# A change to a kernel

A Trainium2 kernel in Tile. Each change is traced through the code before it is run; then its result is given, and at the end why.

## The inputs

From the reference program:

~~~python
D_MODEL = 2048
BATCH = 1
SEQ = 256
DEPTH = 2
MIX_WIDTH = 2048
CONV_WIDTH = 1024
CONV_KERNEL = 31
MOBA_HEADS = 8
MOBA_HEAD_DIM = 128
MOBA_WIDTH = MOBA_HEADS * MOBA_HEAD_DIM
MOBA_BLOCK = 256
MOBA_TOPK = 3
MOBA_QCHUNK = 32
EVEN_IN = 3 * CONV_WIDTH + 4 * MOBA_WIDTH
DSA_HEADS = 16
DSA_HEAD_DIM = 128
DSA_WIDTH = DSA_HEADS * DSA_HEAD_DIM
Q_LORA = 512
KV_LORA = 256
IDX_HEADS = 16
IDX_DIM = 64
DSA_TOPK_MAX = 256
DSA_QCHUNK = 128
ODD_IN = Q_LORA + KV_LORA + IDX_DIM + IDX_HEADS + DSA_WIDTH
N_EVEN = (DEPTH + 1) // 2
N_ODD = DEPTH // 2
EPS = 1e-6
DEPTH_2 = 1
CHUNK = 64
GDN_HEAD_DIM = 128
GDN_WIDTH = D_MODEL // 2
GDN_HEADS = GDN_WIDTH // GDN_HEAD_DIM
SC_WIDTH = D_MODEL - GDN_WIDTH
GDN_CONV = 4
SC_CONV = 3
FFN_CONV = 3
N_MEM = 256
XATTN_HEADS = 4
XATTN_HEAD_DIM = D_MODEL // XATTN_HEADS
D_FF = ((8 * D_MODEL // 3 + 255) // 256) * 256
N_MIX_IN = 4 * GDN_WIDTH + 2 * GDN_HEADS + 3 * SC_WIDTH
_drawn_inputs = setup_inputs
def setup_inputs(seed=0):
    out = dict(first_inputs(seed))
    for name, value in second_inputs(seed + 1).items():
        if name != "x":
            out[name + "_2"] = value
    return out
def setup_inputs(seed=0):
    import zlib
    import numpy as np
    out = dict(_drawn_inputs(seed))
    spreads = {}
    factors = {'even_norm': 7.387,
     'even_b_glu': 8.0,
     'even_b_dw': 5.939,
     'even_conv_ln_g': 8.0,
     'even_conv_ln_b': 8.0,
     'even_b_pw': 6.928,
     'odd_norm': 4.069,
     'odd_q_norm': 5.566,
     'odd_kv_norm': 8.0,
     'odd_ik_ln_g': 5.506,
     'odd_ik_ln_b': 6.53,
     'mix_norm_2': 3.703,
     'gdn_out_norm_2': 34.821,
     'xattn_norm_2': 8.0,
     'mem_norm_2': 8.0,
     'ffn_norm_2': 21.149,
     'final_norm_2': 7.853}
    for name, (base, spread) in spreads.items():
        noise = np.random.default_rng([zlib.crc32(name.encode()), seed]).standard_normal(out[name].shape)
        drawn = base * np.exp(spread * noise) if base else spread * noise
        out[name] = jnp.asarray(drawn.astype(out[name].dtype))
    for name, factor in factors.items():
        out[name] = (out[name] * factor).astype(out[name].dtype)
    return out
~~~

## The kernel

This version passes the check below. Parts that the changes do not touch are left out, as marked.

~~~python
from collections import deque
from contextlib import ExitStack
import numpy as np
import concourse.bass as bass
from concourse import mybir
F32 = mybir.dt.float32
F32R = mybir.dt.float32r
AF = mybir.ActivationFunctionType
OP = mybir.AluOpType
AX = mybir.AxisListType
P = 128
T = 256
# ... lines 13 to 23 left out
VOFF = {}
# ... lines 25 to 29 left out
def masks():
    i = np.arange(P)
    same = lambda b: (i[:, None] // b) == (i[None, :] // b)
    row, col = i[:, None], i[None, :]
    causal = np.where(col <= row, 0.0, NEG)
    causal384 = np.concatenate([causal, np.zeros((P, P)), causal], 1)
    utri = (row <= col).astype(np.float64)
    mincl = np.where(row <= col, 0.0, NEG)
    up = []
    for b in (16, 32, 64):
        up.append((same(2 * b) & ((row // b) % 2 == 0) & ((col // b) % 2 == 1)).astype(np.float64))
    c0 = np.concatenate([np.eye(P), causal384], 1).astype(np.float32)
    c1 = np.concatenate([utri, np.ones((P, P)), mincl, same(16).astype(np.float64)] + up, 1).astype(np.float32)
    return c0, c1
def units(w):
    k, m = w.shape
# ... lines 46 to 51 stand in the diff
        w.reshape(k // (P * nk), nk, P, m // 512, 512).transpose(3, 0, 2, 1, 4).reshape(-1, P, nk * 512))
def cols(v):
    return v.reshape(-1, P).T
def feature_major(a):
    return np.ascontiguousarray(a.T.reshape(-1, P, a.shape[0]).transpose(1, 0, 2))
def layout(i):
    even_in = i["even_w_in"][0]
    odd_in = i["odd_w_in"][0]
    odd_in = np.concatenate([odd_in[:, :848], np.zeros((2048, 48), np.float32), odd_in[:, 848:]], 1)
    mix_in = i["w_mix_in_2"][0]
    mix_in = np.concatenate(
        [mix_in[:, :4096], mix_in[:, 4112:], mix_in[:, 4096:4112], np.zeros((2048, 112), np.float32)], 1)
    def late_first(w):
        return np.concatenate([w[1024:], w[:1024]], 0)
    def last_last(w):
        return np.concatenate([w[1024:1920], w[:1024], w[1920:]], 0)
    qb = units(i["odd_w_qb"][0]).reshape(8, 2, 4, P, P)
    uk = np.stack([units(i["odd_w_uk"][0, h].T) for h in range(16)]).reshape(8, 2, 2, P, P)
    uv = i["odd_w_uv"][0].reshape(8, 2, 2, P, P).transpose(0, 2, 1, 3, 4).reshape(8, 4, P, P)
    heads = np.concatenate([uv, np.concatenate([qb, uk], 2).reshape(8, 12, P, P)], 1)
    taps = lambda w: w.T.reshape(-1, P, w.shape[0]).transpose(1, 0, 2).reshape(P, -1)
    v = {
# ... lines 74 to 77 left out
        "ik_g": np.concatenate([i["odd_ik_ln_g"][0]] * 2)[:, None],
        "ik_b": np.concatenate([i["odd_ik_ln_b"][0]] * 2)[:, None],
# ... lines 80 to 82 left out
        "a_log": np.broadcast_to(i["gdn_a_log_2"][0], (P, 8)),
        "dt_bias": np.broadcast_to(i["gdn_dt_bias_2"][0], (P, 8)),
# ... lines 85 to 87 left out
    c0, c1 = masks()
    return {
        "x": feature_major(i["x"][0]), "mem": feature_major(i["mem_2"][0]),
        "vec": np.ascontiguousarray(np.concatenate([v[n] for n, _ in VEC], 1)),
# ... lines 92 to 103 stand in the diff
class XT:
    def __init__(self, ap=None):
        self.ap, self.done = ap, set()
    def parts(self, i):
        return self.ap[:, i, :T], self.ap[:, i, T:]
class Program:
    AHEAD = 3
    RAW = 5
    CONV = 1.45
    def __init__(self, nc, tc, ctx, d, out):
        self.nc, self.tc, self.ctx, self.d, self.out = nc, tc, ctx, d, out
        pool = lambda name, bufs=1, **k: ctx.enter_context(tc.tile_pool(name=name, bufs=bufs, **k))
        self.const = pool("const")
        self.ring = pool("ring")
        self.big = pool("big")
        self.tmp = pool("tmp")
        self.psum = pool("psum", space=bass.MemoryType.PSUM)
        self.tasks, self.bg, self.credit, self.rate = [], deque(), 0.0, 0
        self.evs, self.r_ok, self.one = [], True, False
# ... lines 123 to 126 left out
    def name(self, s):
        self.n += 1
        return f"{s}_{self.n}"
    def t(self, pool, tag, shape, bufs=1, dt=F32):
        return pool.tile(list(shape), dt, tag=tag, name=self.name(tag), bufs=bufs)
    def ps(self, tag="sd", bufs=4):
        return self.psum.tile([P, 512], F32, tag=tag, name=self.name(tag), bufs=bufs)
    def v(self, name, i=0, n=1):
        o, _ = VOFF[name]
# ... lines 136 to 143 left out
    def split_hi(self):
        hi = self.t(self.ring, "hi", (P, 1024), bufs=self.AHEAD + 2, dt=F32R)
        self.nc.scalar.activation(hi, self.raws[len(self.high)], AF.Copy)
        self.high.append(hi)
    def split(self):
# ... lines 149 to 151 left out
        lo = self.t(self.ring, "lo", (P, 1024), bufs=self.AHEAD + 1, dt=F32R)
        self.nc.vector.tensor_sub(lo, self.raws.pop(n), self.high[n].bitcast(F32))
        self.half.append((self.high[n], lo))
        self.load()
    def unit(self, width=1):
        n, o = divmod(self.uo, 8)
        last = len(self.plan)
        while len(self.half) < min(n + 1 + self.AHEAD, last):
            self.split()
        if o >= 4 and len(self.high) < min(n + 2 + self.AHEAD, last):
            self.split_hi()
        self.uo += width
        hi, lo = self.half[n]
        if n:
            self.half[n - 1] = self.high[n - 1] = None
        s = slice(o * P, (o + width) * P)
        return hi[:, s], lo[:, s]
    def sub(self):
        for e in list(self.evs):
            if (self.r_ok or not e[1]) and next(e[0], True):
                self.evs.remove(e)
        self.credit = self.credit + self.rate if self.bg else 0.0
        while self.bg and self.credit >= 1:
            self.credit -= 1
            g = self.bg.popleft()
            if next(g, True) is None:
                self.bg.insert(min(1, len(self.bg)), g)
        for g in list(self.tasks):
            if next(g, True):
                self.tasks.remove(g)
    @staticmethod
    def pause(n):
        for _ in range(n):
            yield
# ... lines 186 to 191 stand in the diff
        ps = self.ps("mm", 3)
        if one:
            ps = ps[:, :T]
        def high(i, hi):
            if one:
                mm(ps, hi, xt.parts(i)[0], start=i == 0, stop=False)
                mm(ps, hi, xt.parts(i)[1], start=False, stop=False)
            else:
                mm(ps, hi, xt.ap[:, i, :], start=i == 0, stop=False)
        def low(i, lo):
            mm(ps[:, :T], lo, xt.parts(i)[0], start=False, stop=i == nk - 1)
        for i in range(0, nk, 2):
            pair = range(i, min(i + 2, nk))
            w = []
            for j in pair:
                self.until(lambda: j in xt.done)
                w.append(self.unit())
                high(j, w[-1][0])
            for j, (_, lo) in zip(pair, w):
                low(j, lo)
            if (i + 2) % every == 0 and i + 2 < nk:
                self.sub()
        self.evs.append((ev(ps), r))
        self.sub()
    def wide(self, xt, nk, width, ev, ts=(0, 1), bank=("mm", 3)):
        mm = self.nc.tensor.matmul
        n = width * P
        def step(ps, t, k, hi, lo):
            a, b = (xt.ap[:, k, o + t * P:o + (t + 1) * P] for o in (0, T))
            mm(ps[:, :n], a, hi, start=k == 0, stop=False)
            mm(ps[:, :n], b, hi, start=False, stop=False)
            mm(ps[:, :n], a, lo, start=False, stop=k == nk - 1)
        if nk * width <= 8:
            w = []
            for k in range(nk):
                self.until(lambda: k in xt.done)
                w.append(self.unit(width))
            for t in range(2):
                ps = self.ps("o", 1) if t else self.ps("mm", 3)
                for k in range(nk):
                    step(ps, t, k, *w[k])
                ev(t, ps)
        else:
            ps = {t: self.ps(*bank) for t in ts}
            for k in range(nk):
                self.until(lambda: k in xt.done)
                hi, lo = self.unit(width)
                for t in ts:
                    step(ps[t], t, k, hi, lo)
                if k < nk - 1:
                    self.sub()
            for t in ts:
                ev(t, ps[t])
        self.sub()
    def merge(self, ps, out=None, r=False):
# ... lines 247 to 264 left out
    def hilo(self, xt, k, y):
        h = xt.ap[:, k, :T]
        self.nc.scalar.activation(h, y, AF.Copy)
        yield
        self.nc.vector.tensor_sub(xt.ap[:, k, T:], y, h.bitcast(F32))
# ... lines 270 to 280 stand in the diff
        self.acc = [self.t(self.tmp, f"acc{j}", (P, T), 1) for j in range(n)]
        self.summed = 0
    def fin_x(self, m, ps, xt, gain, scales=(None,)):
        nc = self.nc
        x = self.x[:, m, :]
        nc.vector.tensor_add(x, ps[:, :T], x)
        nc.vector.tensor_add(x, ps[:, T:], x)
        yield
        if xt is not None:
            h = xt.ap[:, m, :T]
            nc.scalar.activation(h, x, AF.Copy, scale=gain)
        sq = []
        for j, s in enumerate(scales):
            sq.append(self.acc[j] if m == 0 else self.t(self.tmp, f"sq{j}", (P, T), 1))
            nc.scalar.activation(sq[j], x, AF.Square, **({} if s is None else {"scale": s}))
        yield
        if xt is not None:
            nc.vector.scalar_tensor_tensor(xt.ap[:, m, T:], x, gain, h.bitcast(F32), op0=OP.mult, op1=OP.subtract)
            xt.done.add(m)
        if m:
            for a, q in zip(self.acc, sq):
                nc.vector.tensor_add(a, a, q)
        self.summed += 1
    def rsqrt_mean(self, out, ps, n):
        self.nc.vector.tensor_scalar(out, ps, 1.0 / n, EPS, op0=OP.mult, op1=OP.add)
        self.power(out, out)
    def make_r(self):
        nc = self.nc
        self.r_ok = False
# ... lines 310 to 319 stand in the diff
            self.bcast_row(ps, c[:, 2 + t:3 + t], t)
        self.r = self.t(self.tmp, "r", (P, T), 2)
        nc.scalar.activation(self.r, ps[:, :T], AF.Copy)
        self.r_ok = True
    def make_r2(self):
        nc = self.nc
        self.r_ok = False
# ... lines 327 to 338 stand in the diff
        self.rsqrt_mean(c[:, 4:6], c[:, 0:2], 2048)
        yield
        nc.vector.tensor_mul(c[:, 4:6], c[:, 4:6], c[:, 2:4])
        yield
        ps = self.ps()
# ... lines 344 to 352 left out
        for m in range(16):
            yield
            x = self.x[:, m, :]
            nc.vector.scalar_tensor_tensor(x, x, self.v("final_norm", m), r1, op0=OP.mult, op1=OP.mult)
    def attn_head(self, pool, qt, kt, vt, mask, scales, done):
        nc = self.nc
        mm = nc.tensor.matmul
        ps = self.ps()
        mm(ps[:, 0:P], qt[:, 0:P], kt[:, 0:P], start=True, stop=True)
        mm(ps[:, P:384], qt[:, P:T], kt, start=True, stop=True)
        s = self.t(pool, "s", (P, 384), 2)
        c = self.t(pool, "sc", (P, 8), 2)
        halves = (slice(0, P), slice(P, 384))
        for t, h in enumerate(halves):
            nc.vector.scalar_tensor_tensor(s[:, h], ps[:, h], scales[t], mask[:, h], op0=OP.mult, op1=OP.add)
        for t, h in enumerate(halves):
            nc.vector.tensor_reduce(c[:, t:t + 1], s[:, h], axis=AX.X, op=OP.max, negate=True)
        yield
        for t, h in enumerate(halves):
# ... lines 372 to 374 left out
        for t, h in enumerate(halves):
            nc.vector.tensor_scalar(s[:, h], s[:, h], c[:, 4 + t:5 + t], None, op0=OP.mult)
        yield from self.pause(3)
        ps = self.ps()
        for j in range(3):
# ... lines 380 to 386 stand in the diff
        yield from done(ps)
    def setup(self):
        nc = self.nc
        self.x = self.big.tile([P, 16, T], F32, tag="x", name="x")
# ... lines 391 to 399 stand in the diff
        x, dx = self.x, self.d["x"]
        part = lambda a, n: (x[:, a:a + n, :], dx[:, a:a + n, :])
        nc.sync.dma_start(self.vec[:, :16], self.d["vec"][:, :16])
# ... lines 403 to 413 left out
        nc.sync.dma_start(c0, self.d["c0"])
    def new_xt(self, pool=None, tag="xt", n=16, bufs=2):
        return XT(self.t(pool or self.big, tag, (P, n, 2 * T), bufs, F32R))
    def square_sum(self, acc, x, scratch):
        nc = self.nc
        sq = scratch.ap[:, 0:8, :].bitcast(F32).rearrange("p m (h t) -> p (m h) t", h=2)
        for j in range(4):
            yield from self.pause(3)
# ... lines 422 to 427 left out
        nc.vector.tensor_add(acc, sq[:, 0, :], sq[:, 1, :])
    def first_xt(self):
        nc = self.nc
        xt = self.new_xt()
        self.start_norm()
        for j in range(4):
            for m in range(4 * j, 4 * j + 4):
                g = self.v("even_norm", m)
                nc.scalar.activation(xt.ap[:, m, :T], self.x[:, m, :], AF.Copy, scale=g)
                nc.vector.scalar_tensor_tensor(xt.ap[:, m, T:], self.x[:, m, :], g, xt.ap[:, m, :T].bitcast(F32),
                                               op0=OP.mult, op1=OP.subtract)
                xt.done.add(m)
# ... lines 440 to 447 left out
    def even(self, xt):
        nc = self.nc
        with self.tc.tile_pool(name="even", bufs=1) as pool:
            u = self.t(pool, "u", (P, 8, T + 30))
            nc.gpsimd.memset(u[:, :, 0:30], 0.0)
            y = [self.t(pool, "y", (P, 4, T), 3) for _ in range(2)]
            sga = self.t(pool, "sga", (P, 8, T))
            val = self.t(pool, "val", (P, 2, 1024))
            yt = self.new_xt()
            w = lambda i, j: self.v("w_dw", i * 31 + j)
            convs = [0]
            def conv(i):
                a = y[i // 4][:, i % 4, :]
                nc.vector.tensor_scalar(a, u[:, i, 0:T], w(i, 0), self.v("b_dw", i), op0=OP.mult, op1=OP.add)
                yield
                for j in range(1, 31):
                    nc.vector.scalar_tensor_tensor(a, u[:, i, j:j + T], w(i, j), a, op0=OP.mult, op1=OP.add)
# ... lines 465 to 472 left out
            def ev_val(i, ps):
# ... lines 474 to 476 left out
                nc.vector.scalar_tensor_tensor(u[:, i, 30:], z, self.v("b_glu", i), sg.pop(i), op0=OP.add, op1=OP.mult)
                self.bg.append(conv(i))
# ... lines 479 to 483 left out
            def ln():
# ... lines 485 to 487 left out
                def total(a, b):
                    yield
                    nc.vector.tensor_add(u[:, 0:4, 0:T], a, b)
                    nc.vector.tensor_add(u[:, 0:2, 0:T], u[:, 0:2, 0:T], u[:, 2:4, 0:T])
# ... lines 492 to 501 stand in the diff
                    self.bcast_row(ps, c[:, t:t + 1], t)
                for j in range(4):
                    a = y[j // 2][:, 2 * (j % 2):2 * (j % 2) + 2, :]
                    nc.vector.tensor_sub(a, a, ps[:, None, :T].to_broadcast([P, 2, T]))
                for j in range(2):
# ... lines 507 to 515 stand in the diff
                for t in range(2):
                    self.bcast_row(ps, c[:, 4 + t:5 + t], t)
                for j in range(4):
# ... lines 519 to 526 left out
                lo = []
                xp.parts = lambda i: (hi[:, i, :], lo[i // 4][:, i % 4, :])
# ... lines 529 to 531 left out
                for j in range(2):
                    lo.append(self.t(pool, "y", (P, 4, T), 3, F32R))
                    nc.vector.tensor_sub(lo[j], y[j], hi[:, 4 * j:4 * j + 4, :].bitcast(F32))
                    xp.done.update(range(4 * j, 4 * j + 4))
# ... lines 536 to 541 left out
            def ev_bg(h, ps):
# ... lines 543 to 546 left out
                self.tasks.append(head(h, g))
            def head(h, g):
                q, k = (hd.pop((h, w)) for w in ("q", "k"))
                def done(ps):
# ... lines 551 to 553 left out
                    yield from self.hilo(yt, h, o)
# ... lines 555 to 564 left out
            for i in range(8):
                self.mtile(xt, 16, lambda ps: ev_gt(i, ps), True)
                self.mtile(xt, 16, lambda ps: ev_val(i, ps), True)
            rs = self.t(pool, "rs", (P, 2))
            nc.vector.tensor_scalar(rs, self.rc[:, 2:4], 128.0 ** -0.5, None, op0=OP.mult)
            rs = [rs[:, 0:1], rs[:, 1:2]]
            rv = [self.rc[:, 2 + t:3 + t] for t in range(2)]
            self.tasks.append(ln())
# ... lines 573 to 575 left out
            for i in range(8):
                self.mtile(xt, 16, lambda ps: ev_gate(i, ps), True)
            for h in range(8):
                if h > 2:
                    self.mtile(xt, 16, lambda ps: ev_q(h, ps))
                self.mtile(xt, 16, lambda ps: ev_k(h, ps), True)
                self.mtile(xt, 16, lambda ps: ev_bg(h, ps), True)
            self.one = True
            for i in range(8):
                self.mtile(xp, 8, lambda ps: ev_pw(i, ps))
            self.one = False
            return self.out_proj(yt, "odd_norm")
    def odd(self, xt, gain):
        nc = self.nc
        mm = nc.tensor.matmul
        with self.tc.tile_pool(name="odd", bufs=1) as pool:
            yt = self.new_xt()
            cq = [self.t(pool, "sg", (P, T), 12) for _ in range(4)]
            ckv = [self.t(pool, "sg", (P, T), 12) for _ in range(2)]
# ... lines 595 to 602 left out
            def norm(src, n, dst, gain, acc):
                for j in range(n):
                    sq = acc if j == 0 else self.t(self.tmp, "sq0", (P, T), 1)
                    nc.scalar.activation(sq, src[j], AF.Square)
# ... lines 607 to 616 stand in the diff
                for t in range(2):
                    self.bcast_row(ps, c[:, 2 + t:3 + t], t)
                for j in range(n):
                    nc.vector.scalar_tensor_tensor(src[j], src[j], self.v(gain, j), ps[:, :T],
                                                   op0=OP.mult, op1=OP.mult)
# ... lines 622 to 624 left out
            def ev_cq(m, ps):
                yield from self.merge(ps, out=cq[m], r=True)
                if m == 3:
                    self.tasks.append(norm(cq, 4, cqx, "q_norm", self.t(pool, "s", (P, T), 2)))
            def ev_ckv(m, ps):
                yield from self.merge(ps, out=ckv[m], r=True)
                if m == 1:
                    self.tasks.append(norm(ckv, 2, ckx, "kv_norm", self.t(pool, "s", (P, T), 2)))
            def ev_ik(ps):
                z = yield from self.merge(ps, out=self.t(pool, "pt", (P, T), 2), r=True)
                self.tasks.append(ik_norm(z))
            def ik_norm(z):
                yield
                ps = self.ps()
                for t in range(2):
                    nc.tensor.transpose(ps[:, t * P:(t + 1) * P], z[:, t * P:(t + 1) * P], self.ident)
# ... lines 641 to 645 left out
                nc.vector.tensor_scalar(iw, a[:, :, 64:80], (16 * 64) ** -0.5, None, op0=OP.mult)
                nc.vector.tensor_reduce(c[:, 0:2], a[:, :, 0:64], axis=AX.X, op=OP.add)
                nc.vector.tensor_scalar(c[:, 0:2], c[:, 0:2], 1.0 / 64, None, op0=OP.mult)
# ... lines 649 to 654 left out
                self.rsqrt_mean(c[:, 4:6], c[:, 2:4], 64)
# ... lines 656 to 675 left out
            def gates(*hs):
                for h in hs:
                    self.mtile(xt, 16, lambda ps: ev_gate(h, ps), True)
# ... lines 679 to 682 left out
            def index(j, iq):
# ... lines 684 to 700 left out
                if j == 7:
                    self.bg.append(topk())
            def topk():
                c = self.t(pool, "top", (P, 16))
                nc.vector.scalar_tensor_tensor(score, self.causal, LOW / NEG, score, op0=OP.mult, op1=OP.add)
                for _ in range(8):
# ... lines 707 to 711 left out
                nc.vector.tensor_scalar(mask, score, 2 * LOW, NEG, op0=OP.is_gt, op1=OP.mult)
                nc.vector.tensor_add(mask, mask, self.causal)
                ok.add("mask")
# ... lines 715 to 717 left out
            def head(h, e, v):
                for _ in range(2 + 2 * e):
                    yield
                q, k = hd.pop((h, "q")), hd.pop((h, "k"))
                def done(ps):
# ... lines 723 to 725 left out
                    nc.vector.scalar_tensor_tensor(o, ps[:, :T], 0.5, sg.pop(h), op0=OP.mult, op1=OP.mult)
                    yield
                    yield from self.hilo(yt, h, o)
                vs = [v[:, t, e * P:(e + 1) * P] for t in range(2)]
                yield from self.attn_head(pool, q, k, vs, mask, (128.0 ** -0.5,) * 2, done)
            for m in range(4):
                self.mtile(xt, 16, lambda ps: ev_cq(m, ps), True)
            for m in range(2):
                self.mtile(xt, 16, lambda ps: ev_ckv(m, ps), True)
            self.mtile(xt, 16, ev_ik, True)
            self.rate = 1
            gates(0, 1, 2)
            for j in range(8):
                self.until(lambda: "ik" in ok and scored[0] >= j - 2)
# ... lines 740 to 746 stand in the diff
                self.wide(ckx, 2, 2, lambda t, ps: nc.scalar.activation(v[:, t, :], ps[:, :T], AF.Copy))
                self.one = True
                for h in (2 * j, 2 * j + 1):
                    self.mtile(cqx, 4, lambda ps: ev_q(h, "q", ps))
                    self.mtile(ckx, 2, lambda ps: ev_q(h, "k", ps))
# ... lines 752 to 759 stand in the diff
        mm = nc.tensor.matmul
        with self.tc.tile_pool(name="mix", bufs=1) as pool:
            c1 = self.t(pool, "c1", (P, 7 * P))
            nc.sync.dma_start(c1, self.d["c1"])
            utri, every, mincl, near = (c1[:, P * j:P * (j + 1)] for j in range(4))
            up = c1[:, 4 * P:].rearrange("p (l c) -> p l c", l=3)
            dram = self.ctx.enter_context(self.tc.tile_pool(name="blocks", bufs=2, space=bass.MemoryType.DRAM))
            yt = self.new_xt()
# ... lines 768 to 774 left out
            def ev_ba(ps):
                z = yield from self.merge(ps, out=self.t(pool, "og", (P, T)), r=True)
                self.tasks.append(gates(z))
            def gates(z):
                yield
                ps = self.ps()
                for t in range(2):
                    nc.tensor.transpose(ps[:, t * P:(t + 1) * P], z[:, t * P:(t + 1) * P], self.ident)
                ab = self.t(pool, "ab", (P, 2, 16))
                e = self.t(pool, "gtmp", (P, 4, 16))
                e0, e1, e2, e3 = (e[:, j, :].rearrange("p (t h) -> p t h", t=2) for j in range(4))
                for t in range(2):
                    nc.vector.tensor_copy(ab[:, t, :], ps[:, t * P:t * P + 16])
                    nc.vector.tensor_add(e1[:, t, :], ab[:, t, 8:16], self.v("dt_bias", 0, 8))
                yield
                nc.scalar.activation(e0, ab[:, :, 0:8], AF.Exp, scale=-1.0)
                nc.scalar.activation(e3[:, 0, :], self.v("a_log", 0, 8), AF.Exp)
                nc.vector.scalar_tensor_tensor(e2, e1, -1.0, e1, op0=OP.mult, op1=OP.max)
                yield
                nc.scalar.activation(e2, e2, AF.Exp, scale=-1.0)
                nc.scalar.activation(e2, e2, AF.Ln, bias=1.0)
                nc.vector.tensor_scalar(e0, e0, 1.0, None, op0=OP.add)
                nc.vector.reciprocal(beta, e0)
                yield
                nc.vector.scalar_tensor_tensor(e1, e1, 0.0, e2, op0=OP.max, op1=OP.add)
                for t in range(2):
                    nc.vector.scalar_tensor_tensor(gcol[:, t, :], e1[:, t, :], -1.0, e3[:, 0, :],
                                                   op0=OP.mult, op1=OP.mult)
                yield from self.pause(3)
                ps = self.ps()
                g = gcol.rearrange("p t h -> p (t h)")
                mm(ps[:, 0:16], utri, g, start=True, stop=True)
                mm(ps[:, 16:32], every, g, start=True, stop=True)
                nc.vector.tensor_copy(gate[:, 1, :], ps[:, 0:16])
                nc.vector.tensor_sub(gate[:, 2, :], ps[:, 16:32], gate[:, 1, :])
                yield
                ok.append(True)
            state, ok = {}, []
            def causal_conv(z, w, n, y):
                nc.scalar.activation(y, z[:, 3:], AF.Copy, scale=w(n - 1))
                yield
                for j in range(n - 2, -1, -1):
                    o = 3 - (n - 1 - j)
                    nc.vector.scalar_tensor_tensor(y, z[:, o:o + T], w(j), y, op0=OP.mult, op1=OP.add)
# ... lines 819 to 822 left out
            def ev_qkv(h, e, ps):
# ... lines 824 to 831 left out
                qk, vf, _ = state[h]
                nc.scalar.activation((qk[:, :T], qk[:, T:], vf)[e], y, AF.Silu)
                if e == 2:
                    self.tasks.append(head(h))
# ... lines 836 to 838 left out
                g = self.t(pool, "sz", (P, T), 4)
                nc.scalar.activation(g, z, AF.Silu)
                state[h][2] = g
# ... lines 842 to 848 stand in the diff
                qk, vf, _ = state[h]
                wide = [slice(T + t * P, T + (t + 1) * P) for t in range(2)]
                c = self.t(pool, "hc", (P, 24), 5)
                pt, pq = self.ps(), self.ps()
                for t in range(2):
                    nc.tensor.transpose(pt[:, halves[t]], qk[:, wide[t]], self.ident)
                    nc.tensor.transpose(pq[:, halves[t]], qk[:, halves[t]], self.ident)
                for t in range(2):
                    nc.tensor.transpose(pt[:, wide[t]], vf[:, halves[t]], self.ident)
# ... lines 858 to 861 left out
                nc.vector.tensor_scalar(c[:, 0:4], c[:, 0:4], EPS, None, op0=OP.add)
# ... lines 863 to 869 left out
                for t in range(2):
                    nc.vector.scalar_tensor_tensor(ends[:, t, :], pg[:, halves[t]], gcum[:, t, h:h + 1], mincl,
                                                   op0=OP.subtract, op1=OP.add)
# ... lines 873 to 876 left out
                nc.vector.tensor_mul(c[:, 8:10], c[:, 8:10], beta[:, :, h])
                nc.vector.tensor_mul(c[:, 10:12], c[:, 2:4], c[:, 6:8])
                nc.vector.tensor_scalar(c[:, 14:16], c[:, 4:6], P ** -0.5, None, op0=OP.mult)
# ... lines 880 to 886 stand in the diff
                    pk = self.ps()
                    n = 2 * T - t * T
                    mm(pk[:, :n], qk[:, wide[t]], both[:, :, t * P:], start=True, stop=True)
                    nc.vector.scalar_tensor_tensor(
# ... lines 891 to 893 left out
                        op0=OP.mult, op1=OP.mult)
# ... lines 895 to 899 left out
                if x == 0:
                    first[h // 2] = self.t(pool, "first", (P, 4, 16), 2)
                nc.vector.tensor_reduce(first[h // 2][:, 2 * x:2 * x + 2, :],
                                        tmp.rearrange("p t (g i) -> p t i g", i=16), axis=AX.X, op=OP.add)
                state[h] += [m, vb, c, kk]
                if x == 1:
                    self.tasks.append(invert(h // 2))
                    for j in (h - 1, h):
                        self.tasks.append(solve(j))
            def invert(n):
# ... lines 910 to 912 left out
                w, xt_ = (self.t(pool, f"blk{j}", (32, T), 1) for j in range(2))
# ... lines 914 to 916 left out
                nc.gpsimd.dma_start(a.rearrange("x p i -> p x i"), first.pop(n))
                nc.gpsimd.dma_start(w, rows(a))
                yield from self.pause(5)
# ... lines 920 to 934 left out
            def solve(h):
# ... lines 936 to 997 left out
                mm(po[:, P:T], m[:, P:T], out[0], start=True, stop=False)
                mm(po[:, P:T], m[:, 512:512 + P], out[1], start=False, stop=True)
                lanes[lane] = True
                held.remove(h)
                for t, s in enumerate(halves):
# ... lines 1003 to 1007 left out
                nc.vector.tensor_scalar(c[:, 16:18], c[:, 16:18], 1.0 / P, EPS, op0=OP.mult, op1=OP.add)
# ... lines 1009 to 1013 left out
                for t, s in enumerate(halves):
                    nc.scalar.activation(og[:, s], po[:, s], AF.Copy, scale=c[:, 20 + t:21 + t])
                yield from self.pause(3)
                ps = self.ps()
                for s in halves:
                    nc.tensor.transpose(ps[:, s], og[:, s], self.ident)
                y = og
                nc.vector.scalar_tensor_tensor(y, ps[:, :T], self.v("out_norm"), state.pop(h)[2],
                                               op0=OP.mult, op1=OP.mult)
                busy["o"] = False
                yield
                yield from self.hilo(yt, 7 + h, y)
            sc = {}
            def ev_sc(i, e, ps):
                if e == 0:
                    sc[i] = yield from self.merge(ps, out=self.t(pool, "scc", (P, T), 1), r=True)
                elif e == 1:
                    z = padded()
                    y = yield from self.merge(ps, r=True)
                    while i not in sc:
                        yield
                    nc.vector.tensor_mul(z[:, 3:], y, sc[i])
                    yield
                    sc[i] = self.t(pool, "scy", (P, T), 1)
                    yield from causal_conv(z, lambda j: self.v("sc_conv", i * 3 + j), 3, sc[i])
                else:
                    z = yield from self.merge(ps, r=True)
                    yield
                    yield
                    nc.vector.tensor_mul(z, z, sc.pop(i))
                    yield
                    yield from self.hilo(yt, i if i < 7 else 15, z)
            self.mtile(xt, 16, ev_ba, True)
            for kind, i in self.mix_order():
                if kind == "h":
                    for e in range(3):
                        self.mtile(xt, 16, lambda ps: ev_qkv(i, e, ps), True)
                elif kind == "z":
                    self.mtile(xt, 16, lambda ps: ev_z(i, ps), True)
                else:
                    for e in range(3):
                        self.mtile(xt, 16, lambda ps: ev_sc(i, e, ps), True)
            return self.out_proj(yt, "xattn_norm")
    @staticmethod
# ... lines 1058 to 1063 left out
    def cross(self, xt):
        nc = self.nc
        mm = nc.tensor.matmul
        scale = 512.0 ** -0.5
        with self.tc.tile_pool(name="cross", bufs=1) as pool:
# ... lines 1069 to 1072 left out
            q = self.t(pool, "q", (P, 16, T))
            ready = []
            def mem_norm():
# ... lines 1076 to 1085 stand in the diff
                for t in range(2):
                    self.bcast_row(ps, c[:, 2 + t:3 + t], t)
                r = self.t(pool, "macc", (P, T), 2)
                nc.vector.tensor_copy(r, ps[:, :T])
                for m in range(16):
                    nc.vector.scalar_tensor_tensor(mem[:, m, :], mem[:, m, :], self.v("mem_norm", m), r,
                                                   op0=OP.mult, op1=OP.mult)
# ... lines 1093 to 1095 left out
            self.tasks.append(mem_norm())
            def ev_q(m, ps):
                yield from self.merge(ps, out=q[:, m, :], r=True)
            for m in range(16):
                self.mtile(xt, 16, lambda ps: ev_q(m, ps), True)
            yt = self.new_xt()
            val, probs = [], {}
            def weigh(h, kt):
                yield from self.pause(2)
                ps = self.ps()
                for t in range(2):
                    for j in range(4):
                        mm(ps[:, t * T:(t + 1) * T], q[:, 4 * h + j, t * P:(t + 1) * P], kt[:, j, :],
# ... lines 1109 to 1111 left out
                nc.vector.tensor_reduce(c[:, 0:2], ps.rearrange("p (t k) -> p t k", t=2), axis=AX.X, op=OP.max)
                nc.vector.tensor_scalar(c[:, 0:2], c[:, 0:2], -scale, None, op0=OP.mult)
# ... lines 1114 to 1118 left out
                for t in range(2):
                    nc.vector.tensor_scalar(p[:, t, :], p[:, t, :], c[:, 4 + t:5 + t], None, op0=OP.mult)
                yield from self.pause(2)
                ps = self.ps()
                for k in range(2):
                    for t in range(2):
                        nc.tensor.transpose(ps[:, k * T + t * P:k * T + (t + 1) * P], p[:, t, k * P:(k + 1) * P], self.ident)
# ... lines 1126 to 1155 left out
    def ffn(self, xt):
        nc = self.nc
        with self.tc.tile_pool(name="ffn", bufs=1) as pool:
# ... lines 1159 to 1186 left out
            def turn():
# ... lines 1188 to 1190 left out
                for g in range(4):
                    for t in range(2):
                        yield from self.pause(3)
                        ps = self.ps()
                        for j in range(4):
                            nc.tensor.transpose(ps[:, j * P:(j + 1) * P], self.x[:, 4 * g + j, t * P:(t + 1) * P],
                                                self.ident)
                        nc.scalar.activation(y[:, t, group(g)], ps, AF.Copy)
            def add(t, g, ps, last):
# ... lines 1200 to 1208 left out
            def leave(t):
                s = c[:, 8 + t:9 + t]
                nc.vector.tensor_reduce(s, c[:, 4 * t:4 * t + 4], axis=AX.X, op=OP.add)
                self.rsqrt_mean(s, s, 2048)
                yield
                for g in range(4):
# ... lines 1215 to 1217 left out
                    else:
                        nc.vector.tensor_scalar(a, a, s, None, op0=OP.mult)
                    (nc.sync if t else nc.gpsimd).dma_start(self.out[:, t, group(g)], a)
            self.tasks.append(turn())
            for half in range(2):
                hid = self.new_xt(pool, "hid", 22, 1)
                for k in range(22):
                    for e in range(2):
                        self.mtile(xt, 16, lambda ps: ev_up(half * 22 + k, e, hid, k, ps), True)
                for g, ts in [(g, (0, 1)) for g in range(4 - half)] + [(3, (0,)), (3, (1,))][:2 * half]:
                    self.wide(hid, 22, 4, lambda t, ps: self.evs.append((add(t, g, ps, half), False)), ts, ("sd", 4))
            self.until(lambda: not self.evs)
# ... lines 1230 to 1239 stand in the diff
        blk = lambda n, *bs: plan.extend((n, 2 * b + h) for b in bs for h in range(2))
        blk("even_in", 24, 25, 26)
        for i in range(8):
            blk("even_in", 8 + i, i)
        blk("even_v", *range(8))
        blk("even_in", *range(16, 24))
        for h in range(8):
            blk("even_in", *(24 + h,)[h < 3:], 32 + h, 40 + h)
        blk("even_pw", *range(4))
# ... lines 1249 to 1259 stand in the diff
            if kind == "h":
                blk("mix_in", i, 8 + i, 16 + i)
            elif kind == "z":
                blk("mix_in", 24 + i)
            else:
                blk("mix_in", 40 + i, 48 + i, 32 + i)
        blk("mix_out", *range(16))
        blk("xq", *range(16))
        blk("xk", *range(16))
        blk("xv", *range(16))
        blk("xo", *range(16))
        for half in range(2):
            for k in range(22):
                blk("up", half * 22 + k, 44 + half * 22 + k)
# ... lines 1274 to 1276 left out
        xt = self.first_xt()
        xt = self.even(xt)
        self.tasks.append(self.make_r())
        gain = self.t(self.const, "g12", (P, 16))
        self.nc.vector.tensor_mul(gain, self.v("final_norm", 0, 16), self.v("mix_norm", 0, 16))
        xt = self.odd(xt, gain)
        self.tasks.append(self.make_r2())
        xt = self.mix(xt)
        self.tasks.append(self.make_r())
        xt = self.cross(xt)
        self.tasks.append(self.make_r())
# ... lines 1288 to 1303 left out
~~~

## The check

Each version is built for the chip and then run in the instruction-level simulator with its race detector on. The run must end, and the outputs must be finite and agree with the reference within bounds. A version can fail by a data race, a semaphore race, a deadlock, NaN or inf, wrong values, a read of memory that it has not written, or a refusal by the build. The simulator fills memory that was never written with NaN and refuses most reads of bytes that still belong to an earlier tile. Tile gives a tile its slot at its first write; tiles of one tag take their slots in the order in which the code first writes them, while other ready work may be reordered; a deadlock over slots is found when the kernel is built. The race detector takes semaphore waits and drains, with what follows from them, as order. Queue order serves between TensorE's matmuls and transposes, except in the row-tile case below; on another engine it does not order a compute instruction's write after an earlier compute instruction's read, whatever the distance. It also counts as data races, when nothing orders them, two engines on one PSUM bank and 32-partition quadrant, reads included; two matmuls from different row tiles of one tiling mode into one bank and quadrant; and two Pool instructions in which different Q7 cores both read or both write the same 16 partitions, the cores being counted from each operand's start partition. A wait on an engine's compute instruction covers its earlier compute instructions. Most reads of SBUF or PSUM bytes last written under another tensor's name are refused, padding included.

## Change 1, to the kernel above

~~~diff
--- before.py
+++ after.py
@@ -46,6 +46,10 @@
     return w.reshape(k // P, P, m // P, P).transpose(2, 0, 1, 3).reshape(-1, P, P)
 def pack(u, n=UNITS):
     return np.ascontiguousarray(u.reshape(-1, n, P, P).transpose(0, 2, 1, 3).reshape(-1, P, n * P))
+def pack_out(w):
+    u = units(w).reshape(16, 16, P, P)
+    first = np.concatenate([u[0, :14], u[1, :14], u[0, 14:], u[1, 14:]])
+    return pack(np.concatenate([first, u[2:].reshape(-1, P, P)]))
 def pack_wide(w, nk=2):
     k, m = w.shape
     return np.ascontiguousarray(
@@ -92,12 +96,12 @@
         "c0": c0, "c1": c1,
         "even_in": pack(units(np.concatenate([even_in[:, :5120], even_in[:, 6144:]], 1))),
         "even_v": pack_wide(even_in[:, 5120:6144]), "even_pw": pack(units(i["even_w_pw"][0])),
-        "even_out": pack(units(late_first(i["even_w_out"][0]))),
+        "even_out": pack_out(late_first(i["even_w_out"][0])),
         "odd_in": pack(units(odd_in)), "odd_iq": pack(units(i["odd_w_iq"][0])),
-        "odd_heads": pack(heads.reshape(-1, P, P)), "odd_out": pack(units(i["odd_w_out"][0])),
-        "mix_in": pack(units(mix_in)), "mix_out": pack(units(last_last(i["w_mix_out_2"][0]))),
+        "odd_heads": pack(heads.reshape(-1, P, P)), "odd_out": pack_out(i["odd_w_out"][0]),
+        "mix_in": pack(units(mix_in)), "mix_out": pack_out(last_last(i["w_mix_out_2"][0])),
         "xq": pack(units(i["w_xq_2"][0])), "xk": pack(units(i["w_xk_2"][0])), "xv": pack_wide(i["w_xv_2"][0]),
-        "xo": pack(units(i["w_xo_2"][0])), "up": pack(units(i["w_ffn_up_2"][0])),
+        "xo": pack_out(i["w_xo_2"][0]), "up": pack(units(i["w_ffn_up_2"][0])),
         "down": np.concatenate([pack_wide(w) for w in np.split(i["w_ffn_down_2"][0], 2)]),
         "gain2": np.ascontiguousarray(np.broadcast_to(i["final_norm_2"], (P, 2048))),
     }
@@ -186,6 +190,23 @@
     def until(self, ready):
         while not ready():
             self.sub()
+    def mpair(self, xt, nk, evs):
+        mm = self.nc.tensor.matmul
+        ps = [self.ps("mm", 3) for _ in evs]
+        for ks in (range(nk - 2), range(nk - 2, nk)):
+            for p, ev in zip(ps, evs):
+                for i in ks[::2]:
+                    w = []
+                    for j in (i, i + 1):
+                        self.until(lambda: j in xt.done)
+                        w.append(self.unit())
+                        mm(p, w[-1][0], xt.ap[:, j, :], start=j == 0, stop=False)
+                    for j, (_, lo) in zip((i, i + 1), w):
+                        mm(p[:, :T], lo, xt.parts(j)[0], start=False, stop=j == nk - 1)
+                    self.sub()
+                if ks[-1] == nk - 1:
+                    self.evs.append((ev(p), False))
+                    self.sub()
     def mtile(self, xt, nk, ev, r=False, every=4):
         mm = self.nc.tensor.matmul
         one = self.one
@@ -270,11 +291,13 @@
         xt.done.add(k)
     def bcast_row(self, out, col, t):
         self.nc.tensor.transpose(out[:, t * P:(t + 1) * P], col.to_broadcast([P, P]), self.ident)
-    def col_sums(self, out, c0, tiles):
-        for t in range(2):
-            for j, a in enumerate(tiles):
-                self.nc.tensor.matmul(out[:, c0 + t:c0 + t + 1], a[:, t * P:(t + 1) * P], self.ones,
-                                      start=j == 0, stop=j == len(tiles) - 1)
+    def sums(self, out, tiles):
+        ps = self.ps()
+        n = 2 * len(tiles)
+        for j, a in enumerate(tiles):
+            for t in range(2):
+                self.nc.tensor.transpose(ps[:, (2 * j + t) * P:(2 * j + t + 1) * P], a[:, t * P:(t + 1) * P], self.ident)
+        self.nc.vector.tensor_reduce(out, ps[:, :n * P].rearrange("p (j f) -> p j f", j=n), axis=AX.X, op=OP.add)
     def power(self, out, a):
         self.nc.gpsimd.tensor_tensor(out=out, in0=a, in1=self.mhalf[:, :a.shape[-1]], op=OP.pow)
     def start_norm(self, n=1):
@@ -310,10 +333,9 @@
         while self.summed < 16:
             yield
         yield from self.pause(2)
-        ps = self.ps()
-        self.col_sums(ps, 0, self.acc[:1])
         c = self.rc = self.t(self.tmp, "rc", (P, 8), 3)
-        self.rsqrt_mean(c[:, 2:4], ps[:, 0:2], 2048)
+        self.sums(c[:, 0:2], self.acc[:1])
+        self.rsqrt_mean(c[:, 2:4], c[:, 0:2], 2048)
         yield from self.pause(3)
         ps = self.ps()
         for t in range(2):
@@ -327,12 +349,9 @@
         while self.summed < 16:
             yield
         yield from self.pause(2)
-        ps = self.ps()
-        self.col_sums(ps, 0, self.acc[:1])
-        self.col_sums(ps, 2, self.acc[1:])
         c = self.t(self.tmp, "rc", (P, 8), 3)
-        nc.vector.tensor_copy(c[:, 6:8], ps[:, 2:4])
-        self.rsqrt_mean(c[:, 2:4], ps[:, 0:2], 2048)
+        self.sums(c[:, 4:8], self.acc)
+        self.rsqrt_mean(c[:, 2:4], c[:, 4:6], 2048)
         yield
         nc.vector.tensor_mul(c[:, 0:2], c[:, 2:4], c[:, 2:4])
         nc.vector.tensor_mul(c[:, 0:2], c[:, 0:2], c[:, 6:8])
@@ -380,7 +399,7 @@
             nc.tensor.transpose(ps[:, j * P:(j + 1) * P], s[:, j * P:(j + 1) * P], self.ident)
         pt = self.t(pool, "pt", (P, 384), 2)
         nc.scalar.activation(pt, ps[:, :384], AF.Copy)
-        yield from self.pause(2)
+        yield from self.pause(3)
         ps = self.ps()
         mm(ps[:, :T], vt[0], pt[:, :T], start=True, stop=False)
         mm(ps[:, P:T], vt[1], pt[:, T:], start=False, stop=True)
@@ -391,9 +410,7 @@
         self.vec = self.const.tile([P, NVEC], F32, name="vec")
         c0 = self.const.tile([P, 512], F32, name="c0")
         self.ident, self.causal = c0[:, :P], c0[:, P:]
-        self.ones = self.const.tile([P, 1], F32, name="ones")
         self.mhalf = self.const.tile([P, 8], F32, name="mhalf")
-        nc.gpsimd.memset(self.ones, 1.0)
         nc.gpsimd.memset(self.mhalf, -0.5)
         warm = self.t(self.tmp, "rc", (P, 8), 3)
         nc.scalar.activation(warm, self.mhalf, AF.Copy)
@@ -492,10 +509,9 @@
                     nc.vector.tensor_add(u[:, 4, 0:T], u[:, 0, 0:T], u[:, 1, 0:T])
                     yield from self.pause(4)
                 yield from total(*y)
-                ps = self.ps()
-                self.col_sums(ps, 0, [u[:, 4, 0:T]])
                 c = self.t(pool, "lnc", (P, 8), 1)
-                nc.vector.tensor_scalar(c[:, 0:2], ps[:, 0:2], 1.0 / 1024, None, op0=OP.mult)
+                self.sums(c[:, 0:2], [u[:, 4, 0:T]])
+                nc.vector.tensor_scalar(c[:, 0:2], c[:, 0:2], 1.0 / 1024, None, op0=OP.mult)
                 yield
                 ps = self.ps()
                 for t in range(2):
@@ -507,9 +523,8 @@
                     yield
                     nc.scalar.activation(u[:, 4 * j:4 * j + 4, 0:T], y[j], AF.Square)
                 yield from total(u[:, 0:4, 0:T], u[:, 4:8, 0:T])
-                ps = self.ps()
-                self.col_sums(ps, 0, [u[:, 4, 0:T]])
-                self.rsqrt_mean(c[:, 4:6], ps[:, 0:2], 1024)
+                self.sums(c[:, 2:4], [u[:, 4, 0:T]])
+                self.rsqrt_mean(c[:, 4:6], c[:, 2:4], 1024)
                 yield
                 yield
                 ps = self.ps()
@@ -607,10 +622,9 @@
                     if j:
                         nc.vector.tensor_add(acc, acc, sq)
                 yield from self.pause(3)
-                ps = self.ps()
-                self.col_sums(ps, 0, [acc])
                 c = self.t(self.tmp, "rc", (P, 8), 3)
-                self.rsqrt_mean(c[:, 2:4], ps[:, 0:2], n * P)
+                self.sums(c[:, 0:2], [acc])
+                self.rsqrt_mean(c[:, 2:4], c[:, 0:2], n * P)
                 yield
                 yield
                 ps = self.ps()
@@ -740,7 +754,7 @@
                 self.one = True
                 self.mtile(cqx, 4, lambda ps: ev_iq(j, ps))
                 self.one = False
-            gates(3, 4, 5, 6)
+            gates(3, 4, 5, 6, 7)
             self.until(lambda: "mask" in ok)
             for j in range(8):
                 v = self.t(pool, "v", (P, 2, T), 2)
@@ -752,8 +766,7 @@
                 self.one = False
                 for e in range(2):
                     self.tasks.append(head(2 * j + e, e, v))
-                gates(7 + j)
-            gates(15)
+                gates(8 + j)
             return self.out_proj(yt, None, gain, lambda m: self.v("final_norm", m))
     def mix(self, xt):
         nc = self.nc
@@ -842,7 +855,7 @@
             held, solved, lanes, busy = set(), set(), [True, True], {"o": False}
             first, inverse = {}, {}
             def head(h):
-                yield from self.pause(4)
+                yield from self.pause(5)
                 while not ok or len(held) == 4:
                     yield
                 held.add(h)
@@ -880,7 +893,7 @@
                 vb = self.t(pool, "vb", (P, T), 4)
                 for t in range(2):
                     nc.vector.tensor_scalar(vb[:, halves[t]], pt[:, wide[t]], c[:, 10 + t:11 + t], None, op0=OP.mult)
-                yield from self.pause(2)
+                yield from self.pause(3)
                 both = qk.rearrange("p (w t) -> p w t", w=2)
                 m = self.t(pool, "m", (P, 6 * P), 4)
                 for t in range(2):
@@ -1076,10 +1089,9 @@
                 acc = self.t(pool, "macc", (P, T), 2)
                 yield from self.square_sum(acc, mem, self.new_xt())
                 yield from self.pause(4)
-                ps = self.ps()
-                self.col_sums(ps, 0, [acc])
                 c = self.t(self.tmp, "rc", (P, 8), 3)
-                self.rsqrt_mean(c[:, 2:4], ps[:, 0:2], 2048)
+                self.sums(c[:, 0:2], [acc])
+                self.rsqrt_mean(c[:, 2:4], c[:, 0:2], 2048)
                 yield
                 yield
                 ps = self.ps()
@@ -1230,10 +1242,13 @@
     def out_proj(self, yt, gain_name, gain=None, scales=None):
         nxt = self.new_xt()
         self.start_norm(1 if scales is None else 2)
-        for m in range(16):
+        def ev(m):
             g = self.v(gain_name, m) if gain is None else gain[:, m:m + 1]
             sc = (None,) if scales is None else (None, scales(m))
-            self.mtile(yt, 16, lambda ps: self.fin_x(m, ps, nxt, g, sc), every=2 if m == 0 else 4)
+            return lambda ps: self.fin_x(m, ps, nxt, g, sc)
+        self.mpair(yt, 16, [ev(0), ev(1)])
+        for m in range(2, 16):
+            self.mtile(yt, 16, ev(m))
         return nxt
     def run(self):
         plan = self.plan
@@ -1249,11 +1264,10 @@
         blk("even_out", *range(16))
         blk("odd_in", *range(10))
         blk("odd_iq", 0, 1)
-        blk("odd_in", *range(10, 14))
+        blk("odd_in", *range(10, 15))
         for j in range(8):
             blk("odd_heads", j)
-            blk("odd_in", 14 + j)
-        blk("odd_in", 22)
+            blk("odd_in", 15 + j)
         blk("odd_out", *range(16))
         blk("mix_in", 56)
         for kind, i in self.mix_order():
~~~

### Trace

1. Hunks in order.
 - `pack_out`: new host packing; the first 32 units of a 2048x2048 weight are reordered.
 - `layout`: `even_out`, `odd_out`, `mix_out`, `xo` use it.
 - `mpair`: new matmul routine holding two tiles of PSUM tag `mm` (3 bufs).
 - `col_sums` becomes `sums`: transposes into one `sd` tile, then a VectorE reduce.
 - `make_r`, `make_r2`: tag `rc`, columns 0:2 or 4:8.
 - `attn_head`: pause 2 to 3 before the value matmuls (tags `pt`, `v`).
 - `setup`: `self.ones` and its memset are removed.
 - `ln`, `norm`, `mem_norm`: converted to `sums`.
 - `odd`: `gates(3..7)`, then `gates(8 + j)`; tag `sg`, 12 bufs.
 - mix `head`: pauses 4 to 5 and 2 to 3.
 - `out_proj`: `mpair` for m = 0, 1, then `mtile` for 2..15.
 - `run`: the order of `odd_in` blocks.

2. Does the packed order equal the consumed order? `units` gives m-major, k-minor units, and `reshape(16, 16, P, P)` is [m, k]. `first` is m0 k0..13, m1 k0..13, m0 k14..15, m1 k14..15: 14+14+2+2 = 32 units. `mpair` with nk = 16 runs `range(14)` for p0, then for p1, then `range(14, 16)` for p0, then p1. `ks[::2]` gives 0, 2, ..., 12 (pairs 0-1 to 12-13), then 14. The unit order is identical, and unit 32 begins m = 2 as `mtile` expects. Pairs start at even unit numbers, so none straddles an 8-unit load. The plan stays sequential, 2 loads per m. All four weights are 2048x2048, so the reshape holds. Cross's closing call is left out; its xo plan entry is unchanged.

3. Accumulation in `mpair`. For p0, `start=j == 0` fires once; `stop=j == nk - 1` fires on the low matmul with j = 15. p0 and p1 are separate `[P, 512]` fp32 tiles, one bank each, so p1's start cannot clear p0's written-bits; the Trainium skill's PSUM page limits the clear to the bank and quadrants of the output. High matmuls cover 512 columns and low ones 256, as `fin_x` reads both halves. Every high matmul uses `xt.ap[:, j, :]`; even and odd both set `self.one = False` first.

4. Can the two held banks starve? Three `mm` slots exist. p0 and p1 take two; `mtile(2)` takes the third. Tasks that run during `sub()` use `self.ps()`, tag `sd`, or in mix also tag `o`. Does anything else in that stretch write an `mm` tile? Only `mtile` and `wide` do, and both are called from the main line. Earlier evictions keep advancing, since each pair is followed by `self.sub()`. Waiting for k = 14, 15 spins in `until`, whose `sub()` runs the tasks and evictions that fill `yt.done`; none of them reads p0 or p1. No cycle.

5. Eviction order. `ev(0)` is appended after p0's k = 15, followed by a `sub`; `ev(1)` comes after p1's. `evs` is walked in list order, so `fin_x(0)` writes `self.acc` by its second step, before `fin_x(1)` adds at its third. `m` is the parameter of `ev`, so there is no late binding in `g` or `sc`. `self.summed` still reaches 16.

6. `sums` arithmetic. For one tile n = 2: the transpose of `a[:, t*P:(t+1)*P]` puts tokens on partitions and features on the free axis; the reduce over f gives one sum per token in column t, what `col_sums` gave. For `make_r2`, n = 4, 512 columns, exactly one bank: columns are acc0 t0, acc0 t1, acc1 t0, acc1 t1. `self.sums(c[:, 4:8], self.acc)` puts acc0 in 4:6 and acc1 in 6:8. The following lines read 4:6 for the mean and 6:8 in the multiply. Later `rsqrt_mean(c[:, 4:6], c[:, 0:2], 2048)` overwrites 4:6 after that use.

7. Legality of `sums`. fp32 transposes use `self.ident` [128,128], as the neighbouring `bcast_row` does; the output is fp32. The reduce has one PSUM input and an SBUF output. It reads only `ps[:, :n * P]`, all written, so no NaN enters. Transposes and reduce meet on one bank, but the reduce depends on every transpose in that tile, so Tile makes it wait. The written-bits of the transposes do not matter, since each writes disjoint columns with nothing accumulated.

8. The other users. In `ln`, `c[:, 0:2]` gets the sums and is scaled in place before `bcast_row`; the variance goes through 2:4 into 4:6. The printed text shows no other use of 2:4. In `norm` and `mem_norm`, 0:2 feeds 2:4. Each `c` is first written by the reduce, under its own name. The pow stays on `c[:, 2:4]` and the like at start partition 0, so each Q7 core meets only its own partitions.

9. Removed names. Printed code holds no further `self.ones` or `col_sums`. Lines left out might, and the print cannot show that; the warm activation reads `mhalf`, still memset.

10. Gates and plan. Odd_in tile 7 + h is gate h. `range(10)` covers tiles 0..6 and gates 0..2; `range(10, 15)` gates 3..7; `15 + j` is gate 8 + j, j = 7 giving 22. This matches `gates(8 + j)`, and all 23 tiles appear once.

11. Does `sg` overflow? First writes: cq takes 0..3, ckv 4..5, gate h index 6 + h. Gate 6 reuses cq's space, normalised before the `iq` matmuls could run. The main line holds gates 0..7 (8 live) before head 0, then adds one per j while two heads retire. Gate 12 (j = 4) is the first to need a gate's space; head 0 has ended long before. Is a gate popped before it exists? Each gate is now produced no later than before: gate 15 in j = 7's single `mtile`, where it used to follow gate 14. Heads meanwhile pause longer, so `sg.pop(h)` is safer.

12. Longer pause in `attn_head` against `v` (2 bufs). In odd, one j makes 1 sub in `wide`, 4 in the small `mtile` calls, 4 in `gates`: 9. Counting from j's start, head 2j+1 first steps at sub 6, yields four times, reaches scores at 10, transposes at about 14 and the value matmul at 17 (18 if the hidden lines 372-374 yield once). `v` of j+2 is written after sub 18, so the reads are emitted first. `pt` (2 bufs): head 2j+2 writes it 9 subs after head 2j, whose matmul follows by 3. Both close.

13. Mix pauses. `qk` and `vf` live a few steps longer; their buffer counts are left out. Work on the same `qk` is spaced by at least three `mtile` calls, 12 subs, per head, and the `held` limit of 4 is unchanged. No printed line makes an earlier task depend on a later one because of the delay; `state.pop(h)[2]` only gains time.

14. Weighing. No fault follows from the printed lines. The riskiest new access is the weight order shared by `pack_out` and `mpair`, closed by `for ks in (range(nk - 2), range(nk - 2, nk))` matching `first`; next is the tight reuse of `v`, closed by the sub count. The residual risk lies in hidden uses of removed names and hidden buffer counts in mix. The forecast is that the version passes.

Verdict before the run: it passes the check (chance of passing: 88 in 100).

### Result

The version passed the check. It also gave the right result on a Trainium2 chip.

## Why change 1 passed

A near version deadlocked:

~~~text
DeadlockException: Deadlock detected!
Tile v_1171_6509 (needed by I-6521, InstActivation from kernel.py::740) is waiting for a slot of tag 'v' of pool 'odd' (bufs=2); all of that tag's slots are held by v_1107_6218, v_1148_6402.
Tile raw_1185_6561 (needed by I-6562, InstDMACopy from kernel.py::141) is waiting for a slot of tag 'raw' of pool 'ring' (bufs=5); all of that tag's slots are held by raw_1132_6328, raw_1139_6361, raw_1150_6405, raw_1162_6463, raw_1173_6512.
Tile mm_1190_6581 (needed by I-6582, InstMatmult from kernel.py::197) is waiting for a slot of tag 'mm' of pool 'psum' (bufs=3); all of that tag's slots are held by mm_1174_6514, mm_1178_6536, mm_1183_6558.
[cut]
~~~

From that version to this one (the hunks that bear on the fault; 5 others are left out):

~~~diff
--- before.py
+++ after.py
@@ -746,9 +767,6 @@
                 for e in range(2):
                     self.tasks.append(head(2 * j + e, e, v))
-                gates(*self.odd_gates(j))
+                gates(8 + j)
             return self.out_proj(yt, None, gain, lambda m: self.v("final_norm", m))
-    @staticmethod
-    def odd_gates(j):
-        return (8 + j,) if j < 4 else () if j == 4 else (7 + j,) if j < 7 else (14, 15)
     def mix(self, xt):
         nc = self.nc
@@ -1248,5 +1268,5 @@
         for j in range(8):
             blk("odd_heads", j)
-            blk("odd_in", *(7 + h for h in self.odd_gates(j)))
+            blk("odd_in", 15 + j)
         blk("odd_out", *range(16))
         blk("mix_in", 56)
~~~

The tightest point is tag `v` (2 bufs) in `odd`: the `v` of iteration j+2 needs the space of the `v` of iteration j, which head 2j+1 reads last, in its value matmuls. In this version every iteration makes 9 `sub()` calls: 1 in `wide`, 4 in the short `mtile` calls, 4 in `gates(8 + j)`. Counted from the start of j, head 2j+1 issues its value matmuls in the 17th (18th if the left-out lines yield once). `v` of j+2 is written after the 18th, so its predecessor's reads stand earlier in the code.

The near version had `() if j == 4` in `odd_gates`, so j = 4 made only 5 calls. The `v` of j = 5 then came after 9 + 5 = 14 calls from the start of j = 3, ahead of head 7's value matmuls. The message fits: `v_1171_6509` waits while `v_1107_6218` and `v_1148_6402` hold both slots. The name counters lie 41 apart and then 23, the short gap being the iteration without a gate, so the three are likely j = 3, 4 and 5. The waiting `raw` and `mm` tiles are likely consequences. The rule, that tiles of one tag are first written in code order and a slot cycle is found at build, comes from the stated check.

The trace in hindsight. The forecast was right. Step 12 decided it: 9 calls an iteration, value matmul at 17 or 18, next write after 18; the near version's deadlock shows how thin that margin is. Step 11's gate order, with step 10's matching blocks, supplies the 4 calls per iteration. Steps 9, 12 and 13 leaned partly on left-out lines: hidden uses of removed names, a possible extra yield in `attn_head`, and buffer counts in mix. The pass settles those doubts for the build and the simulator, and the chip gave the right result. Step 14 named the weight order as riskiest and the reuse of `v` only next; the near version points to `v`.

To carry over. When work between rotating tiles is moved or a pause is added, count the scheduler steps in the shortest stretch of `bufs` iterations, and check that the last read of the old tile is issued before the new tile's first write.
